# A change to a kernel

A Trainium2 kernel in raw Bass. Each change is traced through the code before it is run; then its result is given, and at the end why.

## The inputs

From the reference program:

~~~python
D_MODEL = 1024
BATCH = 1
SEQ = 256
DEPTH = 2
N_A_LAYERS = DEPTH // 2
N_B_LAYERS = DEPTH - N_A_LAYERS
HGRN_HEADS = 8
HGRN_DK = D_MODEL // HGRN_HEADS
HGRN_DV = D_MODEL // HGRN_HEADS
HGRN_CHUNK = 64
DIFF_HEADS = 8
DIFF_DH = D_MODEL // (2 * DIFF_HEADS)
DIFF_DV = 2 * DIFF_DH
Q_BLOCK = 128
N_EXPERTS = 16
N_GROUPS = 4
EXPERTS_PER_GROUP = N_EXPERTS // N_GROUPS
TOP_K = 2
D_EXPERT = 512
MOE_BLOCK = 128
DEEPNORM_ALPHA = (2.0 * DEPTH) ** 0.25
DEEPNORM_BETA = (8.0 * DEPTH) ** -0.25
LN_EPS = 1e-5
RMS_EPS = 1e-6
kernel_name = "yoco_hgrn2_diffattn_grouped_moe"
_drawn_inputs = setup_inputs
def setup_inputs(seed: int = 0) -> dict:
    key = jax.random.key(seed)
    ks = jax.random.split(key, 20)
    D = D_MODEL
    nrm = jax.random.normal
    f32 = jnp.float32
    d_a = HGRN_HEADS * HGRN_DK
    d_bq = 2 * DIFF_HEADS * DIFF_DH
    d_bv = DIFF_HEADS * DIFF_DV
    return {
        "x": nrm(ks[0], (BATCH, SEQ, D), f32),
        "a_w_in": nrm(ks[1], (N_A_LAYERS, D, 4 * d_a), f32) * D ** -0.5,
        "a_lb": nrm(ks[2], (N_A_LAYERS + 1, d_a), f32) * 0.1,
        "a_norm_g": 1.0 + 0.02 * nrm(ks[3], (N_A_LAYERS, HGRN_HEADS, HGRN_DV), f32),
        "a_w_out": nrm(ks[4], (N_A_LAYERS, d_a, D), f32) * d_a ** -0.5 * DEEPNORM_BETA,
        "kv_w": nrm(ks[5], (D, d_bq + d_bv), f32) * D ** -0.5,
        "b_w_q": nrm(ks[6], (N_B_LAYERS, D, d_bq), f32) * D ** -0.5,
        "b_lam": nrm(ks[7], (N_B_LAYERS, 4, DIFF_DH), f32) * 0.1,
        "b_subln_g": 1.0 + 0.02 * nrm(ks[8], (N_B_LAYERS, DIFF_DV), f32),
        "b_w_out": nrm(ks[9], (N_B_LAYERS, d_bv, D), f32) * d_bv ** -0.5 * DEEPNORM_BETA,
        "ln1_g": 1.0 + 0.02 * nrm(ks[10], (DEPTH, D), f32),
        "ln1_b": 0.02 * nrm(ks[11], (DEPTH, D), f32),
        "ln2_g": 1.0 + 0.02 * nrm(ks[12], (DEPTH, D), f32),
        "ln2_b": 0.02 * nrm(ks[13], (DEPTH, D), f32),
        "router_w": nrm(ks[14], (D, N_EXPERTS), f32) * D ** -0.5,
        "router_b": 0.01 * nrm(ks[15], (N_EXPERTS,), f32),
        "moe_w_gate": nrm(ks[16], (DEPTH, N_EXPERTS, D, D_EXPERT), f32) * D ** -0.5,
        "moe_w_up": nrm(ks[17], (DEPTH, N_EXPERTS, D, D_EXPERT), f32) * D ** -0.5,
        "moe_w_down": nrm(ks[18], (DEPTH, N_EXPERTS, D_EXPERT, D), f32) * D_EXPERT ** -0.5 * DEEPNORM_BETA,
    }
def setup_inputs(seed=0):
    import zlib
    import numpy as np
    out = dict(_drawn_inputs(seed))
    spreads = {}
    factors = {'a_norm_g': 4.729, 'b_subln_g': 5.101}
    for name, (base, spread) in spreads.items():
        noise = np.random.default_rng([zlib.crc32(name.encode()), seed]).standard_normal(out[name].shape)
        drawn = base * np.exp(spread * noise) if base else spread * noise
        out[name] = __import__('jax').numpy.asarray(drawn.astype(out[name].dtype))
    for name, factor in factors.items():
        out[name] = (out[name] * factor).astype(out[name].dtype)
    return out
~~~

## The kernel

This version passes the check below. Parts that the changes do not touch are left out, as marked.

~~~python
import math
from contextlib import ExitStack
import concourse.bass as bass
from concourse import mybir
F32 = mybir.dt.float32
F32R = mybir.dt.float32r
BF16 = mybir.dt.bfloat16
I32 = mybir.dt.int32
ALU = mybir.AluOpType
ACT = mybir.ActivationFunctionType
AX = mybir.AxisListType
P = 128
D = 1024
T = 256
TT = T // P
KT = D // P
# ... lines 17 to 20 left out
E = 16
GROUPS = 4
F = 512
FT = F // P
SLOTS = 64
PAIRS = E // 2
COLS = 512
# ... lines 28 to 33 left out
RING = 2
(V0, V1, HP0, HP1, HP2, HP3, G0, G1, AO0, AO1,
 K0, Q0, K1, Q1, BV0, BV1, BO0, BO1) = range(18)
HP = [HP0, HP1, HP2, HP3]
COLUMNS = HP + [K0, Q0, K1, Q1]
SPLIT = [n for n in range(18) if n not in (V0, K0)]
HALF = COLS // 2
BANK_A, BANK_B, BANK_C, BANK_D = 4, 5, 6, 7
def build(nc, ins, out):
    ctx = ExitStack()
    with ctx:
        def sb(name, shape, dt=F32):
            return ctx.enter_context(nc.sbuf_tensor(name, shape, dt))
        def sem(name):
            return ctx.enter_context(nc.semaphore(name))
        dense = sb("dense", [P, RING, KT, COLS])
        with nc.sbuf_tensor("w_hi", [P, 2, KT, COLS], F32R) as w_hi, \
                nc.sbuf_tensor("w_lo", [P, 2, KT, COLS], F32R) as w_lo, \
                nc.sbuf_tensor("x_hi", [P, KT, T], F32R) as x_hi, \
                nc.sbuf_tensor("x_lo", [P, KT, T], F32R) as x_lo:
            pass
        w_gate = sb("w_gate", [P, 2, KT, F])
        w_up = sb("w_up", [P, 2, KT, F])
        w_down = sb("w_down", [P, 2, FT, D])
# ... lines 58 to 71 left out
        pcol = sb("pcol", [P, 25])
# ... lines 73 to 121 left out
        xe = carve(KT, 2 * SLOTS)
# ... lines 123 to 126 left out
        put = carve(T)
        o_pick = carve(TT, SLOTS)
        o_pick_g = carve(TT, SLOTS)
        o_xe = carve(KT, SLOTS)
# ... lines 131 to 134 left out
        o_put = carve(T, parts=SLOTS)
        assert place[0] <= scratch.shape[1]
        ps = ctx.enter_context(nc.psum_tensor("ps", [P, 8, COLS], F32))
# ... lines 138 to 140 left out
        ln_in = sem("ln_in")
        dense_in = [[sem(f"dense_in{r}_{j}") for j in range(2)] for r in range(RING)]
# ... lines 143 to 153 stand in the diff
        dve_step = sem("dve_step")
        act_step = sem("act_step")
# ... lines 156 to 158 left out
        proj_ready = sem("proj_ready")
        tp_ready = sem("tp_ready")
# ... lines 161 to 203 left out
        pick_ready = sem("pick_ready")
        pickg_ready = sem("pickg_ready")
        xe_ps = sem("xe_ps")
        xe_act = sem("xe_act")
        xe_dve = sem("xe_dve")
        gate_ps = sem("gate_ps")
        silu_ready = sem("silu_ready")
        up_ps = sem("up_ps")
        h_ready = sem("h_ready")
# ... lines 213 to 215 left out
        put_done = sem("put_done")
        yc_ps = sem("yc_ps")
        yd_ps = sem("yd_ps")
        ys_act = sem("ys_act")
        ys_dve = sem("ys_dve")
        acc_ps = sem("acc_ps")
        o_free = sem("o_free")
# ... lines 223 to 232 left out
        oht_ready = sem("oht_ready")
# ... lines 234 to 238 left out
        for hp, n in enumerate(HP):
# ... lines 240 to 254 left out
        def parts_of(n, j):
            i = SPLIT.index(n)
# ... lines 257 to 259 left out
        def _(sp):
# ... lines 261 to 264 left out
            source = {V0: (w_in, 2 * D), V1: (w_in, 2 * D + COLS), G0: (w_in, 3 * D), G1: (w_in, 3 * D + COLS),
                      AO0: (a_out, 0), AO1: (a_out, COLS), K0: (kv, 0), K1: (kv, COLS), Q0: (w_q, 0),
                      Q1: (w_q, COLS), BV0: (kv, D), BV1: (kv, D + COLS), BO0: (b_out, 0), BO1: (b_out, COLS)}
            def load_dense(n):
                if n - RING in SPLIT:
                    sp.wait_ge(lo_ready, parts_of(n - RING, 1)[1])
                elif n >= RING:
                    sp.wait_ge(*multiplied(n - RING, 1))
                r = n % RING
                for j in range(2):
                    if n in HP:
# ... lines 276 to 278 left out
                        w = cols(*source[n])[:, :, j * HALF:(j + 1) * HALF]
# ... lines 280 to 286 stand in the diff
                sp.wait_ge((gate_ps, up_ps, yd_ps)[which], pairs)
            finished = sp.alloc_register("sp_finished")
            sp.reg_mov(finished, 1)
            def count_overflow(pair):
                for e in range(2):
                    count = sp.value_load(extra[0:1, bass.ds(2 * pair + e, 1)], min_val=0, max_val=T // SLOTS)
                    sp.reg_add(finished, finished, count)
            sp.dma_start(x[:, 0, :], ins["x"][0, 0:P, :]).then_inc(x_in, 16)
            sp.dma_start(x[:, 1, :], ins["x"][0, P:T, :]).then_inc(x_in, 16)
            for layer in range(LAYERS):
                blocks = range(V0, AO1 + 1) if layer == 0 else range(K0, BO1 + 1)
                for i, n in enumerate(blocks):
# ... lines 299 to 313 stand in the diff
                        read_by(which, pairs)
# ... lines 315 to 320 stand in the diff
            sp.wait_ge(out_sem, 16 * TT)
        @block.gpsimd
        def _(pool):
# ... lines 324 to 343 left out
            step(pool.iota(iota_i[:, :], pattern=[[1, T]], base=0, channel_multiplier=0))
# ... lines 345 to 351 left out
            for hp in range(4):
# ... lines 353 to 360 left out
                for h in range(2):
                    at = h * T
# ... lines 363 to 365 left out
                last.then_inc(k_ready, 1)
# ... lines 367 to 373 stand in the diff
                                       ALU.mult).then_inc(pickg_ready, 1)
        @block.scalar
        def _(act):
            def load_ln(i):
                layer, which = divmod(i, 2)
                for j, name in enumerate(("g", "b")):
                    row = ins[f"ln{which + 1}_{name}"][layer:layer + 1, :]
# ... lines 381 to 395 left out
            def transposed(call):
                xt_calls[0] += 2
                for i, bank in enumerate((0, 2)):
                    act.wait_ge(tp_ready, 4 * call + bank + 1)
                    nc.scalar.activation(xT[:, 2 * bank:2 * bank + 2, :].rearrange("p k t -> p (k t)"),
                                         ps[:, bank, :], ACT.Copy).then_inc(xT_act, 1)
            def split_x():
                act.wait_ge(xT_act, xt_calls[0])
                act.wait_ge(xT_dve, xt_calls[0])
# ... lines 405 to 411 stand in the diff
                                                    ACT.Identity, scale=scale(2 * bank + j))
                    last.then_inc(x_hi_ready, 1)
            def split(n, halves=(0, 1)):
                for j in halves:
                    slot_, _ = parts_of(n, j)
                    if SPLIT.index(n) >= 2:
                        act.wait_ge(*multiplied(SPLIT[SPLIT.index(n) - 2], j))
                    act.wait_ge(*arrival(n, j))
                    cols = slice(j * HALF, (j + 1) * HALF)
                    nc.scalar.activation(w_hi[:, slot_, :, cols], dense[:, n % RING, :, cols],
                                         ACT.Copy).then_inc(hi_ready, 1)
            def take(n, j, dst, sem_done, func=ACT.Copy):
                act.wait_ge(proj_ready, 2 * n + j + 1)
                nc.scalar.activation(dst, ps[:, 4 + 2 * (n % 2) + j, :], func).then_inc(sem_done, 1)
            def heads_out(k):
# ... lines 427 to 430 left out
                bank = 3 if k < 4 else 2 + k % 2
                junk = f if k < 4 else mix[:, 6, :]
                src = ps[:, bank, :].rearrange("p (h t d) -> p h t d", h=2, t=TT)
                for h in range(2):
                    for t in range(TT):
                        at = 2 * hp + h
                        nc.scalar.activation(junk[:, (2 * h + t) * P:(2 * h + t + 1) * P], src[:, h, t, :], ACT.Square,
                                             accum_out=ss[:, t * HEADS + at:t * HEADS + at + 1])
                last = nc.scalar.activation(o[:, :, 2 * hp * P:(2 * hp + 2) * P].rearrange("p t (h d) -> p h t d", h=2),
                                            src, ACT.Copy)
# ... lines 441 to 450 left out
            split(V1)
            split_x()
            split(HP0)
            for n in (V0, V1):
                take(n, 0, v[:, 0, n * COLS:(n + 1) * COLS], v_act)
# ... lines 456 to 465 stand in the diff
                    act.wait_ge(q_ready, hp)
                nc.scalar.activation(e3, b, ACT.Exp)
# ... lines 468 to 473 stand in the diff
                nc.scalar.activation(kbT[:, :, :].rearrange("p h d -> p (h d)"), ps[:, 1, 0:2 * P],
                                     ACT.Copy).then_inc(kbt_ready, 1)
            for i, n in enumerate((G0, G1)):
                for j in range(2):
                    take(n, j, g[:, j, i * COLS:(i + 1) * COLS], g_ready, ACT.Sigmoid)
                if i == 0:
                    split(AO0)
            heads_out(3)
            root(next(roots), 2 * HEADS)
            split_scaled(1, lambda k: pcol[:, 16 + k:17 + k])
            split(AO1)
            def moe(layer):
                def overflow(count, done):
                    with act.If(count > 1):
                        with act.Fori(1, count, 1):
                            act.wait_ge(oxe_ps, done)
                            nc.scalar.activation(o_xe[:, :, :].rearrange("p k s -> p (k s)"), ps[:, BANK_A, :],
                                                 ACT.Copy).then_inc(oxe_ready, 1)
                            act.wait_ge(ogu_ps, done)
                            nc.scalar.activation(o_silu[SLOTS:P, :], ps[0:SLOTS, BANK_C, :],
                                                 ACT.Silu).then_inc(osilu_ready, 1)
                            act.wait_ge(oht_ps, done)
                            nc.scalar.activation(o_hT[:, :, :].rearrange("p j s -> p (j s)"),
                                                 ps[:, BANK_A, 0:FT * SLOTS], ACT.Copy).then_inc(oht_ready, 1)
                            act.reg_add(done, done, 1)
                def take_xe(value):
# ... lines 500 to 523 stand in the diff
            done = act.alloc_register("act_done")
            act.reg_mov(done, 1)
# ... lines 526 to 531 left out
            act.wait_ge(acc_ps, PAIRS + 1)
            split(Q0)
            transposed(3)
            split_x()
            split(K1)
            reload_ln(2)
            def take_kq(i):
                dst = (kT, qT)[i % 2]
                take((K0, Q0, K1, Q1)[i], 0, dst[:, 4 * (i // 2):4 * (i // 2) + 2, :].rearrange("p h t -> p (h t)"), kq_act)
            def probabilities(h):
# ... lines 542 to 545 left out
                for c in range(2):
                    for qt, (lo, hi) in enumerate(((0, P), (P, 3 * P))):
# ... lines 548 to 580 left out
            split_scaled(4, lambda k: pcol[:, 24:25])
# ... lines 582 to 588 left out
        def _(dve):
# ... lines 590 to 595 left out
            def transposed(call):
                for bank in (1, 3):
                    dve.wait_ge(tp_ready, 4 * call + bank + 1)
                    V.tensor_copy(xT[:, 2 * bank:2 * bank + 2, :].rearrange("p k t -> p (k t)"),
                                  ps[:, bank, :]).then_inc(xT_dve, 1)
# ... lines 601 to 613 stand in the diff
                    slot_, count = parts_of(n, j)
                    dve.wait_ge(hi_ready, count)
                    cols = slice(j * HALF, (j + 1) * HALF)
                    V.tensor_tensor(w_lo[:, slot_, :, cols], dense[:, n % RING, :, cols],
                                    w_hi[:, slot_, :, cols].bitcast(F32), ALU.subtract).then_inc(lo_ready, 1)
            def take(n, j, dst, sem_done):
                dve.wait_ge(proj_ready, 2 * n + j + 1)
                V.tensor_copy(dst, ps[:, 4 + 2 * (n % 2) + j, :]).then_inc(sem_done, 1)
# ... lines 622 to 650 left out
            def residual_projection(n):
                for j in range(TT):
                    dve.wait_ge(proj_ready, 2 * n + j + 1)
# ... lines 654 to 665 left out
            V.tensor_tensor(lb[:, 8:16], a1, rs[:, 0, 0:8], ALU.subtract).then_inc(pcol_ready, 1)
# ... lines 667 to 673 left out
            step(V.tensor_tensor(lam[:, 5:6], lam[:, 3:4], lam[:, 2:3], ALU.subtract))
# ... lines 675 to 677 left out
            split(V1)
            split_x(1)
            split(HP0)
            for n in (V0, V1):
                take(n, 1, v[:, 1, n * COLS:(n + 1) * COLS], v_dve)
            split(HP1)
            def chunks_of(ap):
                return ap.rearrange("p (c n) -> p c n", n=CHUNK)
            def state_out(hp):
                dve.wait_ge(st_ps, hp + 1)
                V.tensor_copy(state[:, :, :].rearrange("p h d -> p (h d)"), ps[:, 2, 0:2 * P]).then_inc(st_ready, 1)
            for hp in range(4):
# ... lines 690 to 692 left out
                for h in range(2):
                    at = 2 * hp + h
                    last = V.tensor_scalar(f[:, h * T:(h + 1) * T], sg[:, h * T:(h + 1) * T],
                                           lb[:, 8 + at:9 + at], lb[:, at:at + 1], ALU.mult, ALU.add)
# ... lines 697 to 703 stand in the diff
                V.tensor_tensor(chunks_of(d1), bc, bc[:, :, CHUNK // 2 - 1:CHUNK // 2].to_broadcast([P, 8, CHUNK]),
# ... lines 705 to 711 stand in the diff
                    dve.wait_ge(sc_ready, hp)
                q = ps[:, 4 + 2 * (HP[hp] % 2) + 1, :]
# ... lines 714 to 718 left out
                for h in range(2):
                    at = h * T + P
                    V.tensor_copy(qbs[:, hp % 2, h, 0:CHUNK], qb[:, at:at + CHUNK])
# ... lines 722 to 729 stand in the diff
                                  ps[:, 0, :].rearrange("p (u t) -> p u t", t=P)).then_inc(scm_ready, 1)
            state_out(3)
            split(AO0)
            def rms(call, pairs):
                dve.wait_ge(o_ready, pairs)
                V.tensor_scalar(rs[:, 0, :], ss[:, :], 1.0 / P, RMS_EPS, ALU.mult, ALU.add).then_inc(var_ready, 1)
                step(rstd(call, 2 * HEADS))
# ... lines 737 to 740 left out
            dve.wait_ge(g_ready, 4)
            for t in range(TT):
# ... lines 743 to 749 stand in the diff
            dve.wait_ge(res_done, 4)
            layer_norm()
            transposed(2)
            def route(layer):
# ... lines 754 to 756 left out
                def pick_first(src, width, const, tmp, result):
                    n = TT
                    m, eq, val = tmp
                    step(V.reduce_max(m, src, axis=AX.X))
                    step(V.tensor_tensor(eq, src, m.unsqueeze(2).to_broadcast([P, n, width]), ALU.is_equal))
# ... lines 762 to 766 left out
                dve.wait_ge(logit_ps, layer + 1)
                raw = te(ps[:, BANK_A, 0:N])
                step(V.reduce_max(m2, raw, axis=AX.X))
                V.tensor_tensor(te(lg), raw, m2.unsqueeze(2).to_broadcast([P, TT, E]), ALU.subtract
                                ).then_inc(logit_ready, 1)
                dve.wait_ge(rexp_ready, layer + 1)
# ... lines 773 to 803 left out
                dve.wait_ge(routed, layer + 1)
# ... lines 805 to 808 left out
                dve.wait_ge(rank_ps, layer + 1)
# ... lines 810 to 818 left out
                dve.wait_ge(slots_ready, layer + 1)
            def moe(layer):
                def pick_pair(index):
                    V.tensor_tensor(pick[:, :, :, :],
                                    iota[:, 0:SLOTS].unsqueeze(1).unsqueeze(1).to_broadcast([P, TT, 2, SLOTS]),
                                    slot[:, :, bass.ds(index, 2)].unsqueeze(3).to_broadcast([P, TT, 2, SLOTS]),
                                    ALU.is_equal).then_inc(pick_ready, 1)
                def overflow(count, done, index):
                    with dve.If(count > 1):
                        with dve.Fori(1, count, 1) as c:
                            dve.wait_ge(o_free, done)
                            V.tensor_tensor(o_pick, iota[:, bass.ds(SLOTS * c, SLOTS)].unsqueeze(1)
                                            .to_broadcast([P, TT, SLOTS]),
                                            slot[:, :, bass.ds(index, 1)].to_broadcast([P, TT, SLOTS]),
                                            ALU.is_equal).then_inc(op_ready, 1)
                            dve.wait_ge(op_ready, done)
                            V.tensor_tensor(o_pick_g, o_pick, gate[:, :, bass.ds(index, 1)].to_broadcast([P, TT, SLOTS]),
                                            ALU.mult).then_inc(opg_ready, 1)
                            dve.wait_ge(oput_ps, done)
                            V.tensor_copy(o_put[:, :], ps[0:SLOTS, BANK_B, 0:T]).then_inc(oput_done, 1)
                            dve.wait_ge(ogu_ps, done)
                            dve.wait_ge(osilu_ready, done)
                            V.tensor_tensor(o_h[:, :], ps[SLOTS:P, BANK_D, :], o_silu[SLOTS:P, :],
                                            ALU.mult).then_inc(oh_done, 1)
                            dve.wait_ge(oy_ps, done)
# ... lines 844 to 850 stand in the diff
                def take_xe(value):
# ... lines 852 to 874 stand in the diff
                        cols = x[:, t, j * COLS:(j + 1) * COLS]
                        last = V.scalar_tensor_tensor(cols, cols, ALPHA, ps[:, 2 * t + j, :], ALU.mult, ALU.add)
                step(last)
            done = dve.alloc_register("dve_done")
            dve.reg_mov(done, 1)
            dve.wait_ge(router_in, 32)
            route(0)
            moe(0)
# ... lines 883 to 889 stand in the diff
                take((K0, Q0, K1, Q1)[i], 1, dst[:, 4 * (i // 2) + 2:4 * (i // 2) + 4, :].rearrange("p h t -> p (h t)"),
# ... lines 891 to 922 left out
            split(Q1)
            masked_scores(0)
            for h in range(1, HEADS):
                masked_scores(h)
                if h == 1:
                    take_kq(2)
                    split(BV0)
# ... lines 930 to 932 left out
                if h == 2:
                    take_kq(3)
                    split(BV1)
                if h == 4:
                    take(BV0, 1, v[:, 1, 0:COLS], v_dve)
                    split(BO0)
            weights(HEADS - 1)
            split(BO1)
            rms(next(roots), 8)
# ... lines 942 to 948 stand in the diff
            layer_norm()
# ... lines 950 to 954 left out
        def _(pe):
            mm = nc.tensor.matmul
            def transposes(call, src):
                for t in range(TT):
                    for k in range(KT):
                        at = (k % 2) * T + t * P
                        last = nc.tensor.transpose(ps[:, k // 2, at:at + P], src[:, t, k * P:(k + 1) * P], ident[:, :])
                        if t == 1 and k % 2:
                            last.then_inc(tp_ready, 1)
                    if t == 0:
                        yield
            def transpose_all(call, src, ready, value):
                pe.wait_ge(ready[0], value)
# ... lines 968 to 974 stand in the diff
                    pe.wait_ge(xT_dve, copied)
            def free(n, j):
                if (n - 2, j) in taken and n not in (K0, Q0):
                    pe.wait_ge(*taken[n - 2, j])
            def products(n, j):
                if n not in SPLIT:
                    pe.wait_ge(*arrival(n, j))
                    yield dense[:, n % RING], xT
# ... lines 983 to 988 stand in the diff
                yield w_hi[:, slot_], x_lo
            def rows(n, j):
                cols = slice(j * HALF, (j + 1) * HALF)
# ... lines 992 to 1005 stand in the diff
                free(n, j)
                terms = list(products(n, j))
                for i in range(2):
                    c = (2 * j + i) * P
                    for m, (w, xs) in enumerate(terms):
                        for k in range(KT):
                            last = mm(ps[:, 4 + 2 * (n % 2) + j, i * T:(i + 1) * T], w[:, k, c:c + P], xs[:, k, :],
                                      start=m == 0 and k == 0, stop=m == len(terms) - 1 and k == KT - 1)
                last.then_inc(proj_ready, 1)
# ... lines 1015 to 1082 left out
            def moe(layer):
# ... lines 1084 to 1092 left out
                pe.wait_ge(routed, layer + 1)
                both = rt[:, 8, :]
                N = TT * E
                mm(ps[:, BANK_B, 0:E], later[:, :], both[:, 0:E], start=True, stop=True)
                mm(ps[:, BANK_B, E:N], later[:, :], both[:, E:N], start=True, stop=False)
                mm(ps[:, BANK_B, E:N], ones[:, :], both[:, 0:E], start=False, stop=True)
                mm(ps[:, BANK_B, N:N + E], ones[:, :], both[:, 0:E], start=True, stop=False)
                mm(ps[:, BANK_B, N:N + E], ones[:, :], both[:, E:N], start=False, stop=True).then_inc(rank_ps, 1)
                c0 = (PAIRS + 1) * layer
                def add_up(matrix, rows_):
                    for t in range(TT):
                        for j in range(2):
                            last = mm(ps[:, 2 * t + j, :], matrix[:, t * P:(t + 1) * P], rows_[:, j * COLS:(j + 1) * COLS],
                                      start=False, stop=True, skip_group_check=True)
                    return last
                def gather_pair():
                    for k in range(KT):
                        at = (k % 4) * P
                        for t in range(TT):
                            last = mm(ps[:, (BANK_C, BANK_D)[k // 4], at:at + P], x[:, t, k * P:(k + 1) * P],
                                      pick[:, t, :, :].rearrange("p e s -> p (e s)"), start=t == 0, stop=t == TT - 1)
                    last.then_inc(xe_ps, 1)
                def both_experts(bank, tokens, w, tiles, first):
                    for k in range(tiles):
                        for e in range(2):
                            half = slice(e * SLOTS, (e + 1) * SLOTS)
# ... lines 1119 to 1128 stand in the diff
                                    last = mm(ps[:, BANK_A, k * SLOTS:(k + 1) * SLOTS], x[:, t, k * P:(k + 1) * P],
# ... lines 1130 to 1145 stand in the diff
                            pe.wait_ge(oh_done, done)
                            for j in range(FT):
# ... lines 1148 to 1153 stand in the diff
                                   start=j == 0, stop=j == FT - 1)
                                last = mm(ps[upper, BANK_D, :], o_hT[:, j, :], w_down[:, e, j, COLS:D],
                                          start=j == 0, stop=j == FT - 1)
                            last.then_inc(oy_ps, 1)
                            pe.wait_ge(oput_done, done)
                            pe.wait_ge(oys_done, done)
# ... lines 1160 to 1182 stand in the diff
                    last.then_inc(ht_ps, 1)
                    add_up(put, ys).then_inc(acc_ps, 1)
                    pe.wait_ge(pickg_ready, pair + 1)
                    for t in range(TT):
                        last = nc.tensor.transpose(ps[:, BANK_B, t * P:(t + 1) * P],
                                                   pick_g[:, t, :, :].rearrange("p e s -> p (e s)"), ident[:, :])
# ... lines 1189 to 1200 stand in the diff
                add_up(put, ys).then_inc(acc_ps, 1)
            done = pe.alloc_register("pe_done")
            pe.reg_mov(done, 1)
            pe.sem_inc(o_free, 1)
# ... lines 1205 to 1208 left out
            def attention_scores(h):
# ... lines 1210 to 1212 left out
                for c in range(2):
                    part = slice(c * DH, (c + 1) * DH)
                    mm(ps[:, 2 * u + c, 0:P], qT[part, h, 0:P], kT[part, h, 0:P], start=True, stop=True)
                    last = mm(ps[:, 2 * u + c, P:3 * P], qT[part, h, P:T], kT[part, h, :], start=True, stop=True)
# ... lines 1217 to 1252 left out
            def attention_out(h):
# ... lines 1254 to 1257 left out
                bank = 2 + hp % 2
# ... lines 1259 to 1291 left out
~~~

## The check

Each version is built for the chip and then run in the instruction-level simulator with its race detector on. The run must end, and the outputs must be finite and agree with the reference within bounds. A version can fail by a data race, a semaphore race, a deadlock, NaN or inf, wrong values, a read of memory that it has not written, or a refusal by the build. The simulator fills memory that was never written with NaN and refuses most reads of bytes that still belong to an earlier tile. The race detector takes semaphore waits and drains, with what follows from them, as order. Queue order serves between TensorE's matmuls and transposes, except in the row-tile case below; on another engine it does not order a compute instruction's write after an earlier compute instruction's read, whatever the distance. It also counts as data races, when nothing orders them, two engines on one PSUM bank and 32-partition quadrant, reads included; two matmuls from different row tiles of one tiling mode into one bank and quadrant; and two Pool instructions in which different Q7 cores both read or both write the same 16 partitions, the cores being counted from each operand's start partition. A wait on an engine's compute instruction covers its earlier compute instructions. Most reads of SBUF or PSUM bytes last written under another tensor's name are refused, padding included.

## Change 1, to the kernel above

~~~diff
--- before.py
+++ after.py
@@ -143,11 +143,13 @@
         hi_ready = sem("hi_ready")
         lo_ready = sem("lo_ready")
         x_hi_ready = sem("x_hi_ready")
+        x_hi_dve = sem("x_hi_dve")
         x_lo_ready = sem("x_lo_ready")
         rows_half = sem("rows_half")
         gate_in = sem("gate_in")
         up_in = sem("up_in")
         down_in = sem("down_in")
+        last_gate_in = sem("last_gate_in")
         out_sem = sem("out_sem")
         consts_ready = sem("consts_ready")
         pool_step = sem("pool_step")
@@ -280,7 +282,8 @@
                     sp.dma_start(dense[:, r, :, j * HALF:(j + 1) * HALF], w).then_inc(dense_in[r][j], 16)
             wg, wu, wd = ins["moe_w_gate"], ins["moe_w_up"], ins["moe_w_down"]
             def load_matrix(layer, which, e, index):
-                src, dst, arrived = ((wg, w_gate, gate_in), (wu, w_up, up_in), (wd, w_down, down_in))[which]
+                src, dst, arrived = ((wg, w_gate, gate_in), (wu, w_up, up_in), (wd, w_down, down_in),
+                                     (wg, dense, last_gate_in))[which]
                 sp.dma_start(dst[:, e, :, :], src[layer, bass.ds(index, 1)].rearrange("one (k p) n -> p (one k) n", p=P)
                              ).then_inc(arrived, 16)
             def read_by(which, pairs):
@@ -299,15 +302,15 @@
                     load_dense(n)
                     if i == 1:
                         if layer:
-                            count_overflow(PAIRS - 1)
                             read_by(2, PAIRS)
-                            sp.wait_ge(o_free, finished)
                         load_matrix(layer, 2, 1, 1)
                 sp.wait_ge(*multiplied(blocks[-1], 1))
                 for which, e in ((0, 0), (0, 1), (1, 0), (1, 1), (2, 0)):
                     load_matrix(layer, which, e, e)
+                for e in range(2):
+                    load_matrix(layer, 3, e, 2 * (PAIRS - 1) + e)
                 sp.wait_ge(slots_ready, layer + 1)
-                with sp.Fori(1, PAIRS, 1) as p:
+                with sp.Fori(1, PAIRS - 1, 1) as p:
                     pairs = PAIRS * layer + p
                     count_overflow(p - 1)
                     for which in range(3):
@@ -315,6 +318,16 @@
                         sp.wait_ge(o_free, finished)
                         for e in range(2):
                             load_matrix(layer, which, e, 2 * p + e)
+                count_overflow(PAIRS - 2)
+                for which in (1, 2):
+                    read_by(which, PAIRS * (layer + 1) - 1)
+                    sp.wait_ge(o_free, finished)
+                    for e in range(2):
+                        load_matrix(layer, which, e, 2 * (PAIRS - 1) + e)
+                count_overflow(PAIRS - 1)
+                if layer == 0:
+                    read_by(0, PAIRS * (layer + 1))
+                    sp.wait_ge(o_free, finished)
             for t in range(TT):
                 sp.wait_ge(x_done[t], 4)
                 sp.dma_start(out[0, t * P:(t + 1) * P, :], x[:, t, :]).then_inc(out_sem, 16)
@@ -367,7 +380,7 @@
             for layer in range(LAYERS):
                 with pool.Fori(0, PAIRS, 1) as i:
                     pool.wait_ge(put_ps, PAIRS * layer + i + 1)
-                    pool.wait_ge(pick_ready, (PAIRS + 1) * layer + i + 1)
+                    pool.wait_ge(pick_ready, PAIRS * layer + i + 1)
                     pool.wait_ge(slots_ready, layer + 1)
                     pool.tensor_tensor(pick_g[:, :, :, :], pick[:, :, :, :],
                                        gate[:, :, bass.ds(2 * i, 2)].unsqueeze(3).to_broadcast([P, TT, 2, SLOTS]),
@@ -405,7 +418,7 @@
                 nc.scalar.activation(x_hi[:, :, :].rearrange("p k t -> p (k t)"), xT[:, :, :].rearrange("p k t -> p (k t)"),
                                      ACT.Copy).then_inc(x_hi_ready, 1)
             def split_scaled(call, scale):
-                for bank in range(4):
+                for bank in (0, 2):
                     act.wait_ge(tp_ready, 4 * call + bank + 1)
                     for j in range(2):
                         last = nc.scalar.activation(x_hi[:, 2 * bank + j, :], ps[:, bank, j * T:(j + 1) * T],
@@ -456,10 +469,8 @@
             split(HP1)
             for hp in range(4):
                 take(HP[hp], 0, sg, sg_ready, ACT.Sigmoid)
-                split(HP[hp] + 2, (0,))
                 act.wait_ge(f_ready, hp + 1)
                 nc.scalar.activation(lf, f, ACT.Ln).then_inc(lf_ready, 1)
-                split(HP[hp] + 2, (1,))
                 act.wait_ge(d_ready, hp + 1)
                 if hp:
                     act.wait_ge(k_ready, hp)
@@ -468,6 +479,7 @@
                 nc.scalar.activation(e1, d1, ACT.Exp)
                 nc.scalar.activation(e2, d1, ACT.Exp, scale=-1.0)
                 nc.scalar.activation(e4, d2, ACT.Exp).then_inc(ex_ready, 1)
+                split(HP[hp] + 2)
                 if hp:
                     heads_out(hp - 1)
                 act.wait_ge(kbt_ps, hp + 1)
@@ -500,24 +512,27 @@
                     act.wait_ge(xe_ps, value)
                     nc.scalar.activation(xe[:, 0:KT // 2, :].rearrange("p k s -> p (k s)"), ps[:, BANK_C, :],
                                          ACT.Copy).then_inc(xe_act, 1)
-                c0 = (PAIRS + 1) * layer
                 act.wait_ge(slots_ready, layer + 1)
                 nc.scalar.activation(ys[:, 0:COLS], seg[:, :], ACT.Copy, scale=0.0).then_inc(ys_act, 1)
-                take_xe(c0 + 1)
-                with act.Fori(0, PAIRS, 1) as i:
+                take_xe(PAIRS * layer + 1)
+                def experts(i, last=False):
                     count_a = act.value_load(chunks[0:1, bass.ds(2 * i, 1)], min_val=0, max_val=T // SLOTS)
                     count_b = act.value_load(chunks[0:1, bass.ds(2 * i + 1, 1)], min_val=0, max_val=T // SLOTS)
                     pair = PAIRS * layer + i
                     act.wait_ge(gate_ps, pair + 1)
                     nc.scalar.activation(silu[:, :], ps[:, BANK_A, :], ACT.Silu).then_inc(silu_ready, 1)
-                    take_xe(c0 + i + 2)
+                    overflow(count_a, done)
+                    overflow(count_b, done)
+                    if not last:
+                        take_xe(pair + 2)
                     act.wait_ge(ht_ps, pair + 1)
                     nc.scalar.activation(hT[:, :, :].rearrange("p j s -> p (j s)"), ps[:, BANK_A, :],
                                          ACT.Copy).then_inc(ht_ready, 1)
                     act.wait_ge(yc_ps, pair + 1)
                     nc.scalar.activation(ys[:, 0:COLS], ps[:, BANK_C, :], ACT.Copy).then_inc(ys_act, 1)
-                    overflow(count_a, done)
-                    overflow(count_b, done)
+                with act.Fori(0, PAIRS - 1, 1) as i:
+                    experts(i)
+                experts(PAIRS - 1, last=True)
             def router_exp(layer):
                 act.wait_ge(logit_ready, layer + 1)
                 nc.scalar.activation(rt[:, 1, :], rt[:, 0, :], ACT.Exp).then_inc(rexp_ready, 1)
@@ -601,13 +616,18 @@
             def split_x(high):
                 dve.wait_ge(x_hi_ready, high)
                 V.tensor_tensor(x_lo[:, :, :], xT[:, :, :], x_hi[:, :, :].bitcast(F32), ALU.subtract).then_inc(x_lo_ready, 1)
-            def split_scaled(call, high, scale):
-                for bank in range(4):
-                    dve.wait_ge(x_hi_ready, high + bank)
+            def split_scaled(i, call, high, scale):
+                for bank in (1, 3):
+                    dve.wait_ge(tp_ready, 4 * call + bank + 1)
                     for j in range(2):
                         k = 2 * bank + j
-                        last = V.scalar_tensor_tensor(x_lo[:, k, :], ps[:, bank, j * T:(j + 1) * T], scale(k),
-                                                      x_hi[:, k, :].bitcast(F32), ALU.mult, ALU.subtract)
+                        last = V.tensor_scalar(x_hi[:, k, :], ps[:, bank, j * T:(j + 1) * T], scale(k), None, ALU.mult)
+                    last.then_inc(x_hi_dve, 1)
+                dve.wait_ge(x_hi_ready, high)
+                dve.wait_ge(x_hi_dve, 2 * i + 2)
+                for k in range(KT):
+                    last = V.scalar_tensor_tensor(x_lo[:, k, :], ps[:, k // 2, (k % 2) * T:(k % 2 + 1) * T], scale(k),
+                                                  x_hi[:, k, :].bitcast(F32), ALU.mult, ALU.subtract)
                 last.then_inc(x_lo_ready, 1)
             def split(n, halves=(0, 1)):
                 for j in halves:
@@ -697,7 +717,6 @@
                 last.then_inc(f_ready, 1)
                 dve.wait_ge(f_ready, hp + 1)
                 V.tensor_scalar(kk, f, -1.0, 1.0, ALU.mult, ALU.add).then_inc(kk_ready, 1)
-                split(HP[hp] + 2, (0,))
                 dve.wait_ge(lf_ready, hp + 1)
                 step(V.tensor_tensor_scan(b, seg[:, :], lf, 0.0, ALU.mult, ALU.add))
                 bc = chunks_of(b)
@@ -705,7 +724,8 @@
                                 ALU.subtract)
                 V.tensor_tensor(chunks_of(d2), bc[:, :, CHUNK - 1:CHUNK].to_broadcast([P, 8, CHUNK]), bc,
                                 ALU.subtract).then_inc(d_ready, 1)
-                split(HP[hp] + 2, (1,))
+                if hp:
+                    state_out(hp - 1)
                 dve.wait_ge(ex_ready, hp + 1)
                 dve.wait_ge(proj_ready, 2 * HP[hp] + 2)
                 if hp:
@@ -722,8 +742,7 @@
                     last = V.tensor_scalar(qbs[:, hp % 2, h, CHUNK:P], qb[:, at + CHUNK:at + P],
                                            e3[:, at + CHUNK - 1:at + CHUNK], None, ALU.mult)
                 last.then_inc(q_ready, 1)
-                if hp:
-                    state_out(hp - 1)
+                split(HP[hp] + 2)
                 dve.wait_ge(sc_ready, hp + 1)
                 V.copy_predicated(scm.rearrange("p (u t) -> p u t", t=P),
                                   causal[:, :].unsqueeze(1).to_broadcast([P, 4, P]),
@@ -743,7 +762,7 @@
                 oh, r = by_head(t)
                 step(V.tensor_tensor(oh, oh, r, ALU.mult))
                 V.tensor_tensor(o[:, t, :], o[:, t, :], g[:, t, :], ALU.mult).then_inc(o_done[t], 1)
-            split_scaled(1, 2, lambda k: pcol[:, 16 + k:17 + k])
+            split_scaled(0, 1, 3, lambda k: pcol[:, 16 + k:17 + k])
             split(AO1)
             residual_projection(AO0)
             residual_projection(AO1)
@@ -844,7 +863,6 @@
                             V.tensor_copy(o_ys[:, 0:COLS], ps[0:SLOTS, BANK_C, :])
                             V.tensor_copy(o_ys[:, COLS:D], ps[SLOTS:P, BANK_D, :]).then_inc(oys_done, 1)
                             dve.reg_add(done, done, 1)
-                c0 = (PAIRS + 1) * layer
                 V.memset(ys[:, COLS:D], 0.0).then_inc(ys_dve, 1)
                 V.memset(put[:, :], 0.0).then_inc(put_done, 1)
                 pick_pair(0)
@@ -852,23 +870,28 @@
                     dve.wait_ge(xe_ps, value)
                     V.tensor_copy(xe[:, KT // 2:KT, :].rearrange("p k s -> p (k s)"), ps[:, BANK_D, :]
                                   ).then_inc(xe_dve, 1)
-                take_xe(c0 + 1)
-                with dve.Fori(0, PAIRS, 1) as i:
+                take_xe(PAIRS * layer + 1)
+                def experts(i, last=False):
                     count_a = dve.value_load(chunks[0:1, bass.ds(2 * i, 1)], min_val=0, max_val=T // SLOTS)
                     count_b = dve.value_load(chunks[0:1, bass.ds(2 * i + 1, 1)], min_val=0, max_val=T // SLOTS)
                     pair = PAIRS * layer + i
-                    dve.wait_ge(pickg_ready, pair + 1)
-                    pick_pair(2 * i + 2)
+                    if not last:
+                        dve.wait_ge(pickg_ready, pair + 1)
+                        pick_pair(2 * i + 2)
                     dve.wait_ge(up_ps, pair + 1)
                     dve.wait_ge(silu_ready, pair + 1)
                     V.tensor_tensor(hid[:, :], ps[:, BANK_B, :], silu[:, :], ALU.mult).then_inc(h_ready, 1)
-                    take_xe(c0 + i + 2)
+                    for e, count in enumerate((count_a, count_b)):
+                        overflow(count, done, 2 * i + e)
+                    if not last:
+                        take_xe(pair + 2)
                     dve.wait_ge(put_ps, pair + 2)
                     V.tensor_copy(put[:, :], ps[:, BANK_B, 0:T]).then_inc(put_done, 1)
                     dve.wait_ge(yd_ps, pair + 1)
                     V.tensor_copy(ys[:, COLS:D], ps[:, BANK_D, :]).then_inc(ys_dve, 1)
-                    for e, count in enumerate((count_a, count_b)):
-                        overflow(count, done, 2 * i + e)
+                with dve.Fori(0, PAIRS - 1, 1) as i:
+                    experts(i)
+                experts(PAIRS - 1, last=True)
                 dve.wait_ge(acc_ps, (PAIRS + 1) * (layer + 1))
                 for t in range(TT):
                     for j in range(2):
@@ -883,7 +906,7 @@
             layer_norm()
             transposed(3)
             split(Q0)
-            split_x(6)
+            split_x(4)
             split(K1)
             def take_kq(i):
                 dst = (kT, qT)[i % 2]
@@ -942,7 +965,7 @@
             for t in range(TT):
                 oh, r = by_head(t)
                 V.tensor_tensor(oh, oh, r, ALU.mult).then_inc(o_done[t], 1)
-            split_scaled(4, 7, lambda k: pcol[:, 24:25])
+            split_scaled(1, 4, 6, lambda k: pcol[:, 24:25])
             residual_projection(BO0)
             residual_projection(BO1)
             dve.wait_ge(res_done, 8)
@@ -968,7 +991,8 @@
                 for _ in transposes(call, src):
                     pe.wait_ge(ready[1], value)
                 if call in (1, 4):
-                    pe.wait_ge(x_hi_ready, {1: 5, 4: 10}[call])
+                    pe.wait_ge(x_hi_ready, {1: 3, 4: 6}[call])
+                    pe.wait_ge(x_hi_dve, {1: 2, 4: 4}[call])
                 else:
                     copied = 2 * (call + 1 - (call > 1) - (call > 4))
                     pe.wait_ge(xT_act, copied)
@@ -983,6 +1007,7 @@
                     return
                 slot_, count = parts_of(n, j)
                 pe.wait_ge(lo_ready, count)
+                pe.wait_ge(x_hi_ready, 1 + 2 * (n >= AO0) + (n >= K0) + 2 * (n >= BO0))
                 yield w_hi[:, slot_], x_hi
                 yield w_lo[:, slot_], x_hi
                 pe.wait_ge(x_lo_ready, 1 + (n >= AO0) + (n >= K0) + (n >= BO0))
@@ -992,14 +1017,14 @@
                 if j == 0:
                     free(n, 0)
                     free(n, 1)
-                terms = list(products(n, j))
-                for t in range(TT):
-                    for i, (w, xs) in enumerate(terms):
+                total = 3 if n in SPLIT else 1
+                for i, (w, xs) in enumerate(products(n, j)):
+                    for t in range(TT):
                         for k in range(KT):
                             last = mm(ps[:, 4 + 2 * (n % 2) + t, cols], xs[:, k, t * P:(t + 1) * P], w[:, k, cols],
-                                      start=i == 0 and k == 0, stop=i == len(terms) - 1 and k == KT - 1)
-                    if j:
-                        last.then_inc(proj_ready, 1)
+                                      start=i == 0 and k == 0, stop=i == total - 1 and k == KT - 1)
+                        if j and i == total - 1:
+                            last.then_inc(proj_ready, 1)
                 if j == 0:
                     last.then_inc(rows_half, 1)
             def columns(n, j):
@@ -1119,10 +1144,11 @@
                             last = mm(ps[half, bank, :], tokens[:, k, half], w[:, e, k, first:first + COLS],
                                       start=k == 0, stop=k == tiles - 1)
                     return last
-                def overflow(e, count, i, done):
+                def overflow(e, count, i, pair, gate_w, done):
                     lower, upper = slice(0, SLOTS), slice(SLOTS, P)
                     with pe.If(count > 1):
                         with pe.Fori(1, count, 1):
+                            pe.wait_ge(silu_ready, pair + 1)
                             pe.wait_ge(op_ready, done)
                             for k in range(KT):
                                 for t in range(TT):
@@ -1130,16 +1156,16 @@
                                               o_pick[:, t, :], start=t == 0, stop=t == TT - 1)
                             last.then_inc(oxe_ps, 1)
                             pe.wait_ge(opg_ready, done)
-                            pe.wait_ge(put_done, c0 + i + 2)
+                            pe.wait_ge(h_ready, pair + 1)
                             for t in range(TT):
                                 last = mm(ps[lower, BANK_B, t * P:(t + 1) * P], o_pick_g[:, t, :], ident[:, :],
                                           start=True, stop=True)
                             last.then_inc(oput_ps, 1)
                             pe.wait_ge(oxe_ready, done)
-                            pe.wait_ge(ys_act, c0 + i + 2)
-                            pe.wait_ge(ys_dve, c0 + i + 2)
+                            pe.wait_ge(ys_act, c0 + i + 1)
+                            pe.wait_ge(ys_dve, c0 + i + 1)
                             for k in range(KT):
-                                mm(ps[lower, BANK_C, :], o_xe[:, k, :], w_gate[:, e, k, :], start=k == 0, stop=k == KT - 1)
+                                mm(ps[lower, BANK_C, :], o_xe[:, k, :], gate_w[:, e, k, :], start=k == 0, stop=k == KT - 1)
                                 last = mm(ps[upper, BANK_D, :], o_xe[:, k, :], w_up[:, e, k, :],
                                           start=k == 0, stop=k == KT - 1)
                             last.then_inc(ogu_ps, 1)
@@ -1148,6 +1174,7 @@
                                 last = mm(ps[:, BANK_A, j * SLOTS:(j + 1) * SLOTS], o_h[:, j * P:(j + 1) * P],
                                           ident[lower, lower], start=True, stop=True)
                             last.then_inc(oht_ps, 1)
+                            pe.wait_ge(down_in, 32 * pair + 32)
                             pe.wait_ge(oht_ready, done)
                             for j in range(FT):
                                 mm(ps[lower, BANK_C, :], o_hT[:, j, :], w_down[:, e, j, 0:COLS],
@@ -1160,23 +1187,30 @@
                             add_up(o_put, o_ys).then_inc(o_free, 1)
                             pe.reg_add(done, done, 1)
                 pe.wait_ge(slots_ready, layer + 1)
-                pe.wait_ge(pick_ready, c0 + 1)
+                pe.wait_ge(pick_ready, PAIRS * layer + 1)
                 gather_pair()
-                with pe.Fori(0, PAIRS, 1) as i:
+                def experts(i, last_pair=False):
                     count_a = pe.value_load(chunks[0:1, bass.ds(2 * i, 1)], min_val=0, max_val=T // SLOTS)
                     count_b = pe.value_load(chunks[0:1, bass.ds(2 * i + 1, 1)], min_val=0, max_val=T // SLOTS)
                     pair = PAIRS * layer + i
-                    pe.wait_ge(gate_in, 32 * pair + 32)
-                    pe.wait_ge(xe_act, c0 + i + 1)
-                    pe.wait_ge(xe_dve, c0 + i + 1)
-                    both_experts(BANK_A, xe, w_gate, KT, 0).then_inc(gate_ps, 1)
+                    pe.wait_ge(xe_act, pair + 1)
+                    pe.wait_ge(xe_dve, pair + 1)
+                    if last_pair:
+                        pe.wait_ge(last_gate_in, 32 * layer + 32)
+                    else:
+                        pe.wait_ge(gate_in, 32 * (pair - layer) + 32)
+                    gate_w = dense if last_pair else w_gate
+                    both_experts(BANK_A, xe, gate_w, KT, 0).then_inc(gate_ps, 1)
                     pe.wait_ge(up_in, 32 * pair + 32)
                     pe.wait_ge(put_done, c0 + i + 1)
                     both_experts(BANK_B, xe, w_up, KT, 0).then_inc(up_ps, 1)
-                    pe.wait_ge(pick_ready, c0 + i + 2)
+                    overflow(0, count_a, i, pair, gate_w, done)
+                    overflow(1, count_b, i, pair, gate_w, done)
                     pe.wait_ge(ys_act, c0 + i + 1)
                     pe.wait_ge(ys_dve, c0 + i + 1)
-                    gather_pair()
+                    if not last_pair:
+                        pe.wait_ge(pick_ready, pair + 2)
+                        gather_pair()
                     pe.wait_ge(h_ready, pair + 1)
                     for j in range(FT):
                         last = nc.tensor.transpose(ps[:, BANK_A, j * P:(j + 1) * P], hid[:, j * P:(j + 1) * P], ident[:, :])
@@ -1189,12 +1223,14 @@
                     last.then_inc(put_ps, 1)
                     pe.wait_ge(down_in, 32 * pair + 32)
                     pe.wait_ge(ht_ready, pair + 1)
-                    pe.wait_ge(xe_act, c0 + i + 2)
-                    pe.wait_ge(xe_dve, c0 + i + 2)
+                    if not last_pair:
+                        pe.wait_ge(xe_act, pair + 2)
+                        pe.wait_ge(xe_dve, pair + 2)
                     both_experts(BANK_C, hT, w_down, FT, 0).then_inc(yc_ps, 1)
                     both_experts(BANK_D, hT, w_down, FT, COLS).then_inc(yd_ps, 1)
-                    overflow(0, count_a, i, done)
-                    overflow(1, count_b, i, done)
+                with pe.Fori(0, PAIRS - 1, 1) as i:
+                    experts(i)
+                experts(PAIRS - 1, last_pair=True)
                 pe.wait_ge(put_done, c0 + PAIRS + 1)
                 pe.wait_ge(ys_act, c0 + PAIRS + 1)
                 pe.wait_ge(ys_dve, c0 + PAIRS + 1)
~~~

### Trace

**Step 1. Hunks in order.**
- Two semaphores are added: `x_hi_dve` and `last_gate_in`.
- SP: `load_matrix` gains a fourth target, `dense`. The layer-1 `o_free` wait goes, pair 7's gate goes to `dense`, the loop runs 1..6, and a tail loads up and down.
- Pool: `pick_ready` base becomes `PAIRS * layer`.
- `split_scaled`: ACT takes PSUM banks 0 and 2, DVE takes 1 and 3. The counts for `x_hi_ready` change.
- HGRN loop: both `split` halves move later, and `state_out(hp - 1)` moves before the `ex_ready` wait.
- MoE on ACT, DVE and PE: the body becomes `experts`, overflow moves up, pair 7 is unrolled, and its extra gather goes.
- PE `products`/`rows`: an `x_hi_ready` wait, lazy terms, and the t loop inside the term loop.

**Step 2. Is `dense` a legal home for the last gate?** It is [P, 2, 8, 512] F32, the shape and dtype of `w_gate`, so `dst[:, e, :, :]` fits. Indices are 14 and 15. In layer 0 the load follows `sp.wait_ge(*multiplied(blocks[-1], 1))`, block 9. PE reached it through `lo_ready`, which follows `hi_ready`, so ACT and DVE reads of both slots are over. PE reads it after `last_gate_in` 32, then 64: two DMAs of 16 each, with no later DMA able to fill the count. The bytes are read under the name `dense`, which wrote them.

**Step 3. Can K0's load overwrite that gate?** K0 is block 10, slot 0. Layer 0 now ends with `read_by(0, PAIRS * (layer + 1))`, gate_ps >= 8, and `sp.wait_ge(o_free, finished)` after `count_overflow(PAIRS - 1)`. Both readers, the main product and overflow through `gate_w`, are covered.

**Step 4. Weight counts.** Gate: pairs 0..6 give 224 in layer 0. Layer 1 pair 8 waits `32 * (8 - 1) + 32` = 256, and pair 14 waits 448, the total. Up and down: p = 1..6 in the loop, pair 7 in the tail with counts 7 or 15, so 32 * pair + 32 holds for every pair. The dropped layer-1 wait on `o_free`: overflow now precedes its pair's `yd_ps`, and the layer-0 tail already waited.

**Step 5. Aliases.** `w_hi`, `w_lo`, `x_hi` and `x_lo` lie under `w_gate`, `w_up` and the first 16 KiB of `w_down`. Layer-1 splits on ACT follow `acc_ps` >= 9. Pair 7 overflow is finished by then too, being earlier on PE. The expert loads into those bytes still follow the last product. No clash.

**Step 6. Does overflow moved up deadlock?** PE at pair i issues gate, up, overflow. ACT does silu, then overflow; DVE does hid, then overflow. PE waits `silu_ready`, `op_ready`, `opg_ready`, `h_ready`: all come before or inside the peers' overflow. `ys_act`/`ys_dve` at c0+i+1 are from pair i-1, or the zero fill for i = 0. `down_in` for pair i is loaded after yd_ps >= pair, which is earlier work. SP waits on overflow of pair p-1 only, while that pair's weights are already present. No cycle.

**Step 7. PSUM in overflow.** BANK_A: after silu, and again after `oxe_ready`. BANK_B: after `h_ready`. BANK_C/D: xe has left (`xe_act`, `xe_dve` at pair+1), and previous y has left. On exit PE waits `oys_done`, then gathers. BANK_A was copied before `oht_ready`. At pair 0 overflow can add into banks 0 to 3 before the zero `add_up`. Overflow's `add_up` may come first, so the initialisation cannot be the zero one; it stands in omitted lines and is not guessed at.

**Step 8. Pick and xe counts.** Picks per layer: 1 + 7 = 8. Pool waits 1..8, then 9..16; PE the same. xe: 8 gathers, 8 takes per engine, waits pair+1 and pair+2. For i = 0: take 1, product waits 1, gather 2, down waits 2. Pair 7 waits 8 and takes none. Does layer 1's `pick_pair(0)` race Pool's last read of `pick`? DVE waits `put_ps` pair+2, and PE reached that increment after `pickg_ready` 8. Ordered. PE's last gather read of `pick` ended before `xe_ps` 8, which DVE waited for.

**Step 9. x_hi counts.** ACT increments: 1, 3, 4, 6. DVE waits 1, 3, 4, 6; PE in `transpose_all` 3 and 6; `products` gives V1 1, AO 3, Q0 4, BO 6. `x_hi_dve` gives 2 and 4, and both are waited by PE before AO and BO. DVE's new write of `x_hi` from PSUM is a one-input `tensor_scalar` into SBUF, with F32R output as `x_lo` already has. It follows `tp_ready`, which PE raised after consuming `x_lo_ready`, so DVE's own earlier reads and PE's reads are ordered. Banks 0 and 2 are read by DVE only after `x_hi_ready` = high, so no bank is shared with ACT. Its read of `pcol` now precedes the wait on ACT; the loading lines of `pcol` are left out, though DVE itself raises `pcol_ready` from the early work.

**Step 10. `rows`.** The t groups live in different banks (4/5 or 6/7). Each starts at i == 0, k == 0 and adds until i == 2. For j = 1 the start clears bits over the finished first half, not data. `proj_ready` rises once per t, in order, twice per block. For V0 total = 1 and the generator yields once. `x_lo_ready` is reached before the third term.

**Step 11. HGRN moves.** Split of block HP[hp]+2 waits for block HP[hp] multiplied, which both engines have already consumed. For `state_out(hp - 1)`, can it overwrite state still read for hp-2? st_ps >= hp follows `kbt_ready` hp, which ACT raised after `heads_out(hp - 2)`, itself after that output. If the state product depends on kbT as its name suggests, this orders it. Could PE need q of pair hp before the state product of hp-1? That would deadlock. The PE order is left out; kbT and scm of hp-1 are finished in the prior iteration, so nothing printed demands it.

**Step 12. Builder limits.** There is no new SBUF. Unrolled `experts(7)` uses integer indices 14 and 15, within `chunks`. More `value_load` sites exist; the Trainium skill does not say how many registers they hold.

**Step 13. Weighing.** No printed line yields a fault. The riskiest new access is the `dense` gate against K0's load, closed by `read_by(0, PAIRS * (layer + 1))` and the `o_free` wait. The residual risk is the early `state_out` against unseen PE order, a hang if wrong. The forecast is a pass.

Verdict before the run: it passes the check (chance of passing: 77 in 100).

### Result

The version passed the check.

## Why change 1 passed

A near version failed with a data race:

~~~text
RaceCondition: Single-core race (core 0)
READ(w_down) without proper synchronization with prior op WRITE(w_down) that updates down_in to 480, but this READ only waited on down_in >= 448. The prior op is SDMA packets on HWDGE queue of SP (qSPDynamicHW) engines 0,1,2,3,4,5,6,7,8,9,10,11,12,13,14,15 (#129 on engine 0).
[cut]
~~~

From that version to this one:

~~~diff
--- before.py
+++ after.py
@@ -1145,5 +1145,5 @@
                                       start=k == 0, stop=k == tiles - 1)
                     return last
-                def overflow(e, count, i, pair, done):
+                def overflow(e, count, i, pair, gate_w, done):
                     lower, upper = slice(0, SLOTS), slice(SLOTS, P)
                     with pe.If(count > 1):
@@ -1166,5 +1166,5 @@
                             pe.wait_ge(ys_dve, c0 + i + 1)
                             for k in range(KT):
-                                mm(ps[lower, BANK_C, :], o_xe[:, k, :], w_gate[:, e, k, :], start=k == 0, stop=k == KT - 1)
+                                mm(ps[lower, BANK_C, :], o_xe[:, k, :], gate_w[:, e, k, :], start=k == 0, stop=k == KT - 1)
                                 last = mm(ps[upper, BANK_D, :], o_xe[:, k, :], w_up[:, e, k, :],
                                           start=k == 0, stop=k == KT - 1)
@@ -1175,4 +1175,5 @@
                                           ident[lower, lower], start=True, stop=True)
                             last.then_inc(oht_ps, 1)
+                            pe.wait_ge(down_in, 32 * pair + 32)
                             pe.wait_ge(oht_ready, done)
                             for j in range(FT):
@@ -1199,10 +1200,11 @@
                     else:
                         pe.wait_ge(gate_in, 32 * (pair - layer) + 32)
-                    both_experts(BANK_A, xe, dense if last_pair else w_gate, KT, 0).then_inc(gate_ps, 1)
+                    gate_w = dense if last_pair else w_gate
+                    both_experts(BANK_A, xe, gate_w, KT, 0).then_inc(gate_ps, 1)
                     pe.wait_ge(up_in, 32 * pair + 32)
                     pe.wait_ge(put_done, c0 + i + 1)
                     both_experts(BANK_B, xe, w_up, KT, 0).then_inc(up_ps, 1)
-                    overflow(0, count_a, i, pair, done)
-                    overflow(1, count_b, i, pair, done)
+                    overflow(0, count_a, i, pair, gate_w, done)
+                    overflow(1, count_b, i, pair, gate_w, done)
                     pe.wait_ge(ys_act, c0 + i + 1)
                     pe.wait_ge(ys_dve, c0 + i + 1)
~~~

Rule, from the code and the race message: a matmul that reads `w_down` must follow a wait covering the DMA that filled it. The change moves `overflow` ahead of PE's main `pe.wait_ge(down_in, 32 * pair + 32)`. In the kernel before the change, both calls stood after that wait, and it protected the reads. Here `pe.wait_ge(down_in, 32 * pair + 32)` inside `overflow` does so, before the two matmuls that read `w_down[:, e, j, ...]`.

The near version lacks that line. Its other differing lines concern another fault: its `overflow` always read `w_gate`, although the last pair's gate weights are in `dense`. That choice does not touch `w_down` or the race reported. Pair 14 (layer 1, `i` = 6) needs 32 * 14 + 32 = 480; pair 13's main wait gave 448. Those are the message's numbers. The message does not print the instruction's name, but pair 14's main products stand behind the 480 wait, so the read is an overflow matmul of pair 14. Waits on `up_in` and `oht_ready` say nothing about the load into `w_down`. The Trainium skill's page "DMA: Bandwidth & Descriptors" agrees: only the full completion count shows that data has landed, and queue placement does not.

The added wait closes no cycle. SP issues pair 14's `w_down` load after `yd_ps` reaches 14 and earlier overflow has raised `o_free`, both earlier PE work. An early read could take old or partly landed weights on a chip; not run.

The trace in hindsight. The forecast was right. No step that bears on the fault is false. Step 11 is too strong in saying that both engines have already consumed block HP[hp]: before its moved `split`, ACT has waited only for the first half, through `take(HP[hp], 0, ...)`, while DVE waits for `proj_ready` at `2 * HP[hp] + 2`. Step 6 came nearest to the deciding line: it showed that the `down_in` load depends only on earlier work, so the wait cannot deadlock. No step says that `overflow` now reads `w_down` ahead of the main wait and that the new inner wait orders it; step 4 only matched counts. Step 7 left the initialisation of banks 0 to 3 to omitted lines, step 9 the loading of `pcol`, step 11 the PE order around `state_out`, step 12 the register supply. The pass settles these for the build and simulator only.

To carry over. When a block that reads a DMA-filled buffer is moved earlier in an engine's stream, list each wait on such a buffer's load that it used to stand behind and check that a wait covering that load now precedes its first read. Also check that the DMA behind that wait does not depend on later work of the waiting engine.
